# A change to a kernel

A Trainium2 kernel in raw Bass. Each change is traced through the code before it is run; then its result is given, and at the end why.

## The inputs

From the reference program:

~~~python
D_MODEL = 1024
BATCH = 1
SEQ = 512
DEPTH = 2
CHUNK = 64
N_MIXERS = 4
Q_BLOCK = 128
EPS = 1e-6
NEG_INF = -1e30
CONV_WIDTH = 3
MLA_HEADS = 16
MLA_Q_LORA = 256
MLA_KV_LORA = 256
MLA_NOPE = 64
MLA_ROPE = 32
MLA_V = 64
ROPE_THETA = 10000.0
GMLP_BLOCK = 128
GMLP_HALF = 2 * D_MODEL
GMLP_GROUPS = 8
GMLP_GC = GMLP_HALF // GMLP_GROUPS
SWA_WINDOW = 128
WIN_CHUNKS = SWA_WINDOW // CHUNK
WIN_KEYS = WIN_CHUNKS * CHUNK
SWA_Q_HEADS = 16
SWA_KV_HEADS = 4
SWA_GROUP = SWA_Q_HEADS // SWA_KV_HEADS
SWA_HD = 64
REL_BUCKETS = 32
REL_MAX_DIST = 128
FFN_HIDDEN = ((8 * D_MODEL + 3 * 256 - 1) // (3 * 256)) * 256
kernel_name = "hybrid_chunk_causal_interleaved_trunk"
_drawn_inputs = setup_inputs
def setup_inputs(seed: int = 0) -> dict:
    key = jax.random.key(seed)
    ks = iter(jax.random.split(key, 40))
    f32 = jnp.float32
    def w(shape, fan_in):
        return jax.random.normal(next(ks), shape, f32) * fan_in ** -0.5
    def gain(shape):
        return 1.0 + 0.05 * jax.random.normal(next(ks), shape, f32)
    na, nb, ncm, nd = (n_layers_of(m) for m in range(N_MIXERS))
    d = D_MODEL
    return {
        "x": jax.random.normal(next(ks), (BATCH, SEQ, d), f32),
        "norm_mix_g": gain((DEPTH, d)),
        "norm_ffn_g": gain((DEPTH, d)),
        "ffn_w_gate": w((DEPTH, d, FFN_HIDDEN), d),
        "ffn_w_up": w((DEPTH, d, FFN_HIDDEN), d),
        "ffn_w_down": w((DEPTH, FFN_HIDDEN, d), FFN_HIDDEN),
        "final_norm_g": gain((d,)),
        "rel_bias": 0.5 * jax.random.normal(next(ks), (REL_BUCKETS, SWA_Q_HEADS), f32),
        "conv_w_in": w((na, d, 3 * d), d),
        "conv_w": w((na, CONV_WIDTH, d), CONV_WIDTH),
        "conv_w_out": w((na, d, d), d),
        "mla_w_dq": w((nb, d, MLA_Q_LORA), d),
        "mla_q_norm_g": gain((nb, MLA_Q_LORA)),
        "mla_w_uq": w((nb, MLA_Q_LORA, MLA_HEADS * (MLA_NOPE + MLA_ROPE)), MLA_Q_LORA),
        "mla_w_dkv": w((nb, d, MLA_KV_LORA + MLA_ROPE), d),
        "mla_kv_norm_g": gain((nb, MLA_KV_LORA)),
        "mla_w_ukv": w((nb, MLA_KV_LORA, MLA_HEADS * (MLA_NOPE + MLA_V)), MLA_KV_LORA),
        "mla_w_o": w((nb, MLA_HEADS * MLA_V, d), MLA_HEADS * MLA_V),
        "gmlp_w_in": w((ncm, d, 2 * GMLP_HALF), d),
        "gmlp_ln_g": gain((ncm, GMLP_HALF)),
        "gmlp_ln_b": 0.02 * jax.random.normal(next(ks), (ncm, GMLP_HALF), f32),
        "gmlp_w_s": w((ncm, GMLP_GROUPS, GMLP_BLOCK, GMLP_BLOCK), GMLP_BLOCK),
        "gmlp_b_s": gain((ncm, GMLP_GROUPS, GMLP_BLOCK)),
        "gmlp_w_out": w((ncm, GMLP_HALF, d), GMLP_HALF),
        "swa_w_qkv": w((nd, d, (SWA_Q_HEADS + 2 * SWA_KV_HEADS) * SWA_HD), d),
        "swa_sinks": jax.random.normal(next(ks), (nd, SWA_Q_HEADS), f32),
        "swa_w_o": w((nd, SWA_Q_HEADS * SWA_HD, d), SWA_Q_HEADS * SWA_HD),
    }
def setup_inputs(seed=0):
    import zlib
    import numpy as np
    out = dict(_drawn_inputs(seed))
    spreads = {}
    factors = {'mla_q_norm_g': 8.0, 'mla_kv_norm_g': 8.0}
    for name, (base, spread) in spreads.items():
        noise = np.random.default_rng([zlib.crc32(name.encode()), seed]).standard_normal(out[name].shape)
        drawn = base * np.exp(spread * noise) if base else spread * noise
        out[name] = __import__('jax').numpy.asarray(drawn.astype(out[name].dtype))
    for name, factor in factors.items():
        out[name] = (out[name] * factor).astype(out[name].dtype)
    return out
~~~

## The kernel

This version passes the check below. Parts that the changes do not touch are left out, as marked.

~~~python
from contextlib import ExitStack
import concourse.bass as bass
from concourse import mybir
F32 = mybir.dt.float32
F32R = mybir.dt.float32r
ACT = mybir.ActivationFunctionType
ALU = mybir.AluOpType
ds = bass.ds
P = 128
EPS = 1e-6
X_BANK, X_BANKS = 3, 4
STAT_BANK = 7
OPS = 7
X_OF = [0, 1, 2, 3, 5, 4, 6]
def make_plan():
# ... lines 16 to 25 left out
    last, count = {}, {}
    banks = []
    for name, (ub, n, unit_slots, tb, tile_banks) in shape.items():
        plan["unit0"][name] = len(slots)
        plan["tile0"][name] = len(banks)
        for i in range(n):
            for u in range(ub):
                s, v = unit_slots[u], len(slots)
                slots.append(s)
                prev_unit.append(last.get(s))
                count[s] = count.get(s, 0) + 1
                nth.append(count[s])
                last[s] = v
# ... lines 39 to 44 left out
    after, trigger = {}, -1
    for w, p in enumerate(prev_unit):
        trigger = max(trigger, -1 if p is None else p)
        after.setdefault(trigger, []).append(w)
    plan.update(slots=slots, prev_unit=prev_unit, nth=nth, prev_tile=prev_tile, after=after,
                units=len(slots), tiles=len(banks))
    return plan
def trunk_kernel(nc, w, consts, out):
    x_dram = w["x"].rearrange("b s d -> (b s) d")
    out_dram = out.rearrange("b s d -> (b s) d")
    S, D = x_dram.shape
    F = w["ffn_w_gate"].shape[2]
    DC = D // P
    FC = F // P
# ... lines 59 to 81 left out
    with ExitStack() as ctx:
# ... lines 83 to 86 left out
        def place(name, dims, dt, offset=None):
# ... lines 88 to 91 left out
            if offset is None:
# ... lines 93 to 115 left out
        _, TMP, TMP_END = place("tmp_region", [P, 3848], F32)
# ... lines 117 to 130 left out
        w_sum, _, e = place("w_sum", [P, 4, S], F32, TMP)
# ... lines 132 to 189 left out
        sq_back = chain_rest
        x_front, _, e2 = place("x_front", [P, 2, 3, N], F32R, SIDE + KP * S * 4)
        assert e2 <= XG
        gained, _, e = place("gained", [P, S], F32, e)
        assert e <= TMP_END
        low, sums, rec = (small[:, 8 * n:8 * n + 8].rearrange("p (b j) -> p b j", b=2) for n in range(3))
        inv_col, minus_inv = small[:, 0:TB], small[:, 4:4 + TB]
        ss_right, ss_left, part_c = small[:, 8:8 + TB], small[:, 16:16 + TB], small[:, 24:24 + TB]
        root_c, inv_c = small[:, 32:32 + TB], small[:, 40:40 + TB]
        ps = ctx.enter_context(nc.psum_tensor("ps", [P, 8, 512], F32))
        def sem(name):
            return ctx.enter_context(nc.semaphore(name))
        ident_in, tables_in, mix_in, gain_in = sem("ident_in"), sem("tables_in"), sem("mix_in"), sem("gain_in")
        x_in = [sem(f"x_in{c}") for c in range(4)]
        raw_in = [sem(f"raw_in{s}") for s in range(4)]
        w_hi, w_lo, w_used = sem("w_hi"), sem("w_lo"), sem("w_used")
        front_hi, front_lo = sem("front_hi"), sem("front_lo")
        mean_set, z_pad, gain_turned, gain_ready = sem("mean_set"), sem("z_pad"), sem("gain_turned"), sem("gain_ready")
        x_turned, x_copied, sq_other, sq_rest = sem("x_turned"), sem("x_copied"), sem("sq_other"), sem("sq_rest")
        tile_free = sem("tile_free")
        x_hi, x_lo = sem("x_hi"), sem("x_lo")
        sq_zero, sq_new, sq_added = sem("sq_zero"), sem("sq_new"), sem("sq_added")
        sum_hi_done, sum_lo_done = sem("sum_hi_done"), sem("sum_lo_done")
        stat_done, root_done, inv_done = sem("stat_done"), sem("root_done"), sem("inv_done")
        conv_step, y_new, y_hi, y_lo = sem("conv_step"), sem("y_new"), sem("y_hi"), sem("y_lo")
        inv_spread, inv_picked, gain_row_in = sem("inv_spread"), sem("inv_picked"), sem("gain_row_in")
        chain_in = [sem(f"chain_in{j}") for j in range(3)]
        side_in = [sem(f"side_in{j}") for j in range(3)]
        own_in = [sem(f"own_in{j}") for j in range(3)]
        chain_added = [sem(f"chain_added{j}") for j in range(3)]
        side_added = [sem(f"side_added{j}") for j in range(3)]
        dw_hi, dw_lo, dw_used = sem("dw_hi"), sem("dw_lo"), sem("dw_used")
        dx_sum, dx_hi, dx_lo = sem("dx_sum"), sem("dx_hi"), sem("dx_lo")
        h_turned, h_copied, tile_done = sem("h_turned"), sem("h_copied"), sem("tile_done")
        added, squared, part_done, gained_done = sem("added"), sem("squared"), sem("part_done"), sem("gained_done")
        root_of, inv_of = sem("root_of"), sem("inv_of")
        h_new, back_turned, back_squared = sem("h_new"), sem("back_turned"), sem("back_squared")
# ... lines 227 to 233 stand in the diff
        rope_step, k_rope_done = sem("rope_step"), sem("k_rope_done")
        lat_sq, lat_added, ms_done, lat_scaled = sem("lat_sq"), sem("lat_added"), sem("ms_done"), sem("lat_scaled")
        log_done, lat_eps_done = sem("log_done"), sem("lat_eps_done")
        lat_hi, lat_lo = sem("lat_hi"), sem("lat_lo")
        k_prod, k_out, v_prod, v_out = sem("k_prod"), sem("k_out"), sem("v_prod"), sem("v_out")
        k_rope_in, q_tables_in = sem("k_rope_in"), sem("q_tables_in")
        q_prod, q_nope, q_rot = sem("q_prod"), sem("q_nope"), sem("q_rot")
        q_rope_in = [sem(f"q_rope_in{pair}") for pair in range(PAIRS)]
        s_prod, s_read, exp_done = sem("s_prod"), sem("s_read"), sem("exp_done")
        rec_done, p_ready, p_turned = sem("rec_done"), sem("p_ready"), sem("p_turned")
        pt_front, pt_back, pv_done = sem("pt_front"), sem("pt_back"), sem("pv_done")
        o_hi, o_lo = sem("o_hi"), sem("o_lo")
        inv_ready = sem("inv_ready")
        stored = sem("stored")
        out_final = [sem("out_final_ve"), sem("out_final_sc")]
        passed = {e.engine: sem(f"passed_{n}") for n, e in (("sp", nc.sync), ("pool", nc.gpsimd), ("dve", nc.vector))}
        def wait(eng, semaphore, value):
            if isinstance(value, int) and value <= 0:
                return
            eng.wait_ge(semaphore, value)
        def wait_apart(eng, semaphore, value):
            wait(eng, semaphore, value)
            if not isinstance(value, int):
                eng.sem_inc(passed[eng.engine], 1)
        def chunked(m):
            return m.rearrange("(c p) n -> p c n", p=P)
        conv_in, conv_out = chunked(w["conv_w_in"][0]), chunked(w["conv_w_out"][0])
        w_dq, w_uq = chunked(w["mla_w_dq"][0]), chunked(w["mla_w_uq"][0])
        w_dkv, w_ukv, w_o = chunked(w["mla_w_dkv"][0]), chunked(w["mla_w_ukv"][0]), chunked(w["mla_w_o"][0])
        gates = [chunked(w["ffn_w_gate"][l]) for l in range(2)]
        ups = [chunked(w["ffn_w_up"][l]) for l in range(2)]
        downs = [chunked(w["ffn_w_down"][l]) for l in range(2)]
        EVERY = (0, 1)
        def last_square(i):
            if i == 0:
                return sq_sum[:, :]
            return gained[:, :] if i == DC - 1 else sq_back[:, (i - 1) % 4 if i < 4 else i - 4, :]
        BACK, BACK_BANK = [4, 5, 6, 7, 0, 1, 2, 3], [2, 3, 4, 5, 6, 7, 2, 3]
        PRODUCTS = [
            ("A11", "chain", 0, True, (0, 1), 0, inv_col),
# ... lines 274 to 277 left out
            ("A12", "own", 6, True, (0, 1), 0, inv_col),
# ... lines 279 to 283 left out
        def hid_block(name, g):
            k0, n = GROUPS_K[g]
            odd, half = {"A11": (0, 0), "A12": (1, 0), "A21": (0, 1), "A22": (1, 1)}[name]
# ... lines 287 to 307 left out
        def w_slot(n, part):
            pos, u = divmod(n, 6)
            k0, count = UNITS[u]
            if pos == LAST_P and u >= 3:
                return w_in_side[:, part, k0 - 6:k0 - 6 + count, :]
            return wgt[:, part, n % 4, 0:count * S].rearrange("p (k m) -> p k m", m=S)
# ... lines 314 to 328 left out
        def down_w_lo(eng, l, n):
            pos, u = divmod(n, 6)
            eng.wait_ge(dw_hi, W_NS * l + UNIT_NO[n])
            nc.vector.tensor_tensor(w_slot(n, 1), w_buffer(PRODUCTS[pos][1], u), w_slot(n, 0).bitcast(F32),
                                    ALU.subtract).then_inc(dw_lo, 1)
        def down_x_sum(eng, l, pos, g):
            if PRODUCTS[pos][0] != "sum":
                return
            if pos == 1:
                eng.wait_ge(op_used, 2 * OPS * PAIRS_F * (l + 1))
                eng.wait_ge(h_new, PAIRS_F * l + sum(GROUPS_K[g]))
                a, b, op = hid_block("A21", g), hid_block("A22", g), ALU.subtract
            else:
                eng.wait_ge(dx_lo, X_NS * l + 3 * (pos - 1) + g + 1)
                a, b, op = {2: (sum_block(g), hid_block("A11", g), ALU.subtract),
                            3: (hid_block("A12", g), sum_block(g), ALU.add),
                            4: (hid_block("A11", g), hid_block("A21", g), ALU.subtract)}[pos]
            nc.vector.tensor_tensor(sum_block(g), a, b, op).then_inc(dx_sum, 1)
        def down_x_hi(eng, l, pos, g):
            if pos == 0:
                eng.wait_ge(h_new, PAIRS_F * l + sum(GROUPS_K[g]))
                if g == 2:
                    eng.wait_ge(op_used, 2 * OPS * PAIRS_F * (l + 1))
# ... lines 352 to 356 left out
        def down_x_lo(eng, l, pos, g):
            eng.wait_ge(dx_hi, X_NS * l + 3 * pos + g + 1)
            nc.vector.tensor_tensor(x_slot(g)[:, 1], x_source(pos, g), x_slot(g)[:, 0].bitcast(F32),
                                    ALU.subtract).then_inc(dx_lo, 1)
# ... lines 361 to 372 left out
        def unit_numbers(name, i, u):
            ub, n, slots, _, _ = shape[name]
            if isinstance(i, int):
# ... lines 376 to 382 left out
        def load_unit(eng, name, i, u):
            v, s, prev, _ = unit_numbers(name, i, u)
            src, n, width = source(name, i, u)
            if prev is not None:
# ... lines 387 to 389 left out
        def split_parts(name, s, n, width, part):
            dst, src = part[:, s, :], raw[:, s, 0:n * width]
# ... lines 392 to 401 left out
        def unit_hi(eng, name, i, u):
# ... lines 403 to 405 left out
            if prev is not None:
# ... lines 407 to 416 left out
        def unit_lo(eng, name, i, u):
# ... lines 418 to 424 left out
            for (dst, src), (hi, _) in zip(split_parts(name, s, n, width, wgt_lo),
                                           split_parts(name, s, n, width, wgt_hi)):
                ins = nc.vector.tensor_tensor(dst, src, hi.bitcast(F32), ALU.subtract)
            ins.then_inc(w_lo, 1)
        def prepare(eng, make, name, i, u):
            ub, n, slots, _, _ = shape[name]
            if isinstance(i, int):
                for v in plan["after"].get(U0[name] + ub * i + u, []):
# ... lines 433 to 436 left out
        def product(acc, wh, wl, xh, xl, first, last):
            nc.tensor.matmul(acc, wh, xh, start=first, stop=False)
            nc.tensor.matmul(acc, wh, xl, start=False, stop=False)
            return nc.tensor.matmul(acc, wl, xh, start=False, stop=last)
        def tile_wait(eng, name, i, t):
            _, _, _, tb, banks = shape[name]
            if isinstance(i, int):
                prev = plan["prev_tile"][T0[name] + tb * i + t]
                if prev is not None:
# ... lines 446 to 448 left out
        def chunk_products(name, i, u, ks, ready, ready0, bank=None):
            pe = nc.tensor
            v, s, _, _ = unit_numbers(name, i, u)
            if ks[0] == 0:
                if bank is None:
# ... lines 454 to 457 left out
            hi, lo = (xg_hi, xg_lo) if ready is x_lo else (hid_hi, hid_lo)
            acc = ps[:, shape[name][4][u] if bank is None else bank, :]
            for k in ks:
                if isinstance(i, int) and i == 0 and u == 0:
                    pe.wait_ge(ready, ready0 + k + 1)
                if isinstance(v, int) and v < 2 and k == DC // 2:
# ... lines 464 to 470 left out
        def first_two(name, ready, ready0, norm=None):
# ... lines 472 to 474 left out
            if norm is not None:
# ... lines 476 to 484 left out
        def mean_rows(part):
            nc.tensor.matmul(ps[:, STAT_BANK, :], mean[:, :], part, start=True, stop=True).then_inc(stat_done, 1)
# ... lines 487 to 500 left out
            nc.scalar.activation(inv[:, :], ps[:, STAT_BANK, :], ACT.Ln, bias=small[:, 48:49]).then_inc(log_done, 1)
            eng.wait_ge(log_done, n + 1)
            nc.scalar.activation(inv[:, :], inv[:, :], ACT.Exp, scale=-0.5).then_inc(inv_ready, 1)
        Q_BANK = [6, 7, 3, 6, 7, 3, 6, 7, 6, 7, 6, 7]
        def q_bank(g, t):
            return Q_BANK[3 * g + t]
        def v_count(n):
            return n + 1 - (n + 1) // TB
        PAIRS_F = FC // 2
        def group_no(l, i, par):
            return i * 2 + (2 * PAIRS_F * l + par)
        def op_no(l, i, par, p):
            return i * (2 * OPS) + (2 * OPS * PAIRS_F * l + OPS * par + p)
        def after(l, i, par):
            if par == 0:
                return l, i, 1
            return l, i + 1, 0
        def blocks(par):
            even, odd = pair_raw[:, par, 0:DC:2, :], pair_raw[:, par, 1:DC:2, :]
            return {"A11": even[:, :, P:2 * P], "A12": odd[:, :, P:2 * P],
                    "A21": even[:, :, 0:P], "A22": odd[:, :, 0:P]}
        def wide(part, n):
            return part[:, n, :].rearrange("p (c m) -> p c m", m=P)
        def part_of(par, part):
            b = blocks(par)
            if part == 0:
                return slice(0, 1), b["A11"].unsqueeze(1)
            if part == 1:
                return slice(1, 4), w_sum[:, 0:3, :].rearrange("p n (c m) -> p n c m", m=P)
            if part == 2:
                return slice(5, 6), w_sum[:, 3:4, :].rearrange("p n (c m) -> p n c m", m=P)
            return slice(4, 7, 2), pair_raw[:, par, 1:DC:2, :].rearrange("p c (n m) -> p n c m", m=P)[:, ::-1]
        PART_SIZE, PART_DONE, USED_BEFORE = [1, 3, 1, 2], [1, 4, 5, 7], [1, 4, 6, 7]
        READY = [1, 4, 4, 4, 7, 5, 7]
        def four(part):
            return part.rearrange("p n (c m) -> p n c m", m=P)
        def make_op_hi(eng, l, i, par, part):
            if part in (0, 3):
# ... lines 539 to 545 stand in the diff
            wait(eng, op_hi, op_no(l, i, par, 0) + PART_DONE[part])
            slots, src = part_of(par, part)
            nc.vector.tensor_tensor(four(op_w_lo[:, slots, :]), src, four(op_w_hi[:, slots, :]).bitcast(F32),
                                    ALU.subtract).then_inc(op_lo, PART_SIZE[part])
        block = ctx.enter_context(nc.Block())
        @block.sync
        def _(sp):
            def load_x(c):
                n = D // 4
                sp.dma_start(x_nat[:, :, c * n:(c + 1) * n],
                             x_dram.rearrange("(t p) d -> p t d", p=P)[:, :, c * n:(c + 1) * n]).then_inc(x_in[c], 16)
            sp.dma_start(ident, consts[:, 0:P]).then_inc(ident_in, 16)
            load_x(0)
            load_unit(sp, "conv_in", 0, 0)
            load_x(1)
            load_unit(sp, "conv_in", 0, 1)
            load_x(2)
            load_x(3)
            def load_group(l, i, par):
                if isinstance(i, int):
                    sp.wait_ge(w_lo, U0[("conv_out", "mla_out")[l]] + 6 + 2 * par)
                else:
                    wait_apart(sp, op_lo, op_no(l, i, par, 0) - OPS)
                m = (gates, ups)[par][l]
                sp.dma_start(pair_raw[:, par, :, :], m[:, :, ds(i * (2 * P), 2 * P)]).then_inc(pair_in[par], 16)
            def load_down(l):
                for u in range(6):
                    if u % 2 == 0:
                        sp.wait_ge(op_lo, op_no(l, PAIRS_F - 1, 1, 0) + (0, OPS, OPS)[u // 2])
                    sp.dma_start(w_buffer("chain", u), down_rows(l, u, 0, 0)).then_inc(chain_in[u // 2], 16)
                sp.wait_ge(op_used, 2 * OPS * PAIRS_F * (l + 1))
                for u in range(6):
                    if u % 2 == 0:
                        sp.wait_ge(dw_used, USED_NS * l + 6 + u + 4)
                    sp.dma_start(w_buffer("side", u), down_rows(l, u, 1, 1)).then_inc(side_in[u // 2], 16)
                for u in range(6):
                    sp.wait_ge(dx_sum, SUM_NS * l + 9 + (1, 1, 2, 2, 3, 3)[u])
                    sp.dma_start(w_buffer("own", u), down_rows(l, u, 1, 0)).then_inc(own_in[u // 2], 16)
# ... lines 584 to 591 left out
            for name in shape:
# ... lines 593 to 611 left out
                if name in ("conv_out", "mla_out"):
# ... lines 613 to 615 left out
                    with sp.Fori(1, PAIRS_F) as i:
# ... lines 617 to 622 left out
                    sp.wait_ge(out_final[1], t - 1)
                sp.dma_start(out_dram[t * P:(t + 1) * P, :], o_nat[:, t, :]).then_inc(stored, 16)
            sp.wait_ge(stored, 16 * TB)
        def latents(pool):
            pool.wait_ge(tile_done, 2)
            pool.dma_start(mask[:, :], consts[:, P:P + S]).then_inc(tables_in, 16)
            for n, table in enumerate((k_own, k_other)):
                pool.dma_start(table[:, :], consts[:, P + (n + 3) * S:P + (n + 4) * S]).then_inc(tables_in, 16)
            for n, table in enumerate((q_cos, q_sin)):
                pool.dma_start(table[:, :], consts[:, P + (n + 1) * S:P + (n + 2) * S]).then_inc(q_tables_in, 16)
        @block.gpsimd
        def _(pool):
            nc.gpsimd.memset(mean[:, :], 1.0 / D).then_inc(mean_set, 1)
            nc.gpsimd.memset(small[:, :], EPS).then_inc(mean_set, 1)
            nc.gpsimd.memset(z[:, 0:2], 0.0).then_inc(z_pad, 1)
            def load_gains(row, g):
                n = g.shape[0]
                pool.dma_start(gain_rows[row:row + n, :], g).then_inc(gain_in, 16)
            load_gains(rows["ffn0"], w["norm_ffn_g"].rearrange("l (r c) -> (l r) c", c=P))
            load_gains(rows["final"], w["final_norm_g"].rearrange("(r c) -> r c", c=P))
            load_gains(rows["tap0"], w["conv_w"].rearrange("a t (r c) -> (a t r) c", c=P))
            load_gains(rows["q_norm"], w["mla_q_norm_g"].rearrange("a (r c) -> (a r) c", c=P))
            load_gains(rows["kv_norm"], w["mla_kv_norm_g"].rearrange("a (r c) -> (a r) c", c=P))
            def add_square(m):
                pool.wait_ge(x_copied, m + 1)
                wait(pool, sq_added, m)
                nc.gpsimd.tensor_tensor(sq[:, :], xT[:, m, :], xT[:, m, :], ALU.mult).then_inc(sq_new, 1)
                pool.wait_ge(sq_new, m + 1)
                pool.wait_ge(sq_zero, 1)
                nc.gpsimd.tensor_tensor(sq_sum[:, :], sq_sum[:, :], sq[:, :], ALU.add).then_inc(sq_added, 1)
            def weight_sums(l, i, par):
                b = blocks(par)
                done = i * 4 + (4 * PAIRS_F * l + 2 * par)
                free = op_no(l, i, par, 0) - OPS
                wait(pool, pair_in[par], i * 16 + 16 * (PAIRS_F * l + 1))
                if not isinstance(free, int) or free >= 0:
                    wait(pool, op_lo, free + 4)
                    wait(pool, sum_done, done)
# ... lines 661 to 669 stand in the diff
                        weight_sums(l, i, par)
            nc.gpsimd.memset(sq_sum[:, :], 0.0).then_inc(sq_zero, 1)
            for m in range(X_POOL):
                add_square(m)
            def normalise(hd):
                par = hd % 2
                for n, js in enumerate(((3, 1), (2, 0))):
                    pool.wait_ge(rec_done, 2 * hd + n + 1)
                    for j in js:
                        blk = prob[:, par, L_OFF[j]:L_OFF[j] + (j + 1) * P]
                        ins = nc.gpsimd.tensor_scalar(blk, blk, rec[:, par, j:j + 1], 1.0, ALU.mult, ALU.mult)
                ins.then_inc(p_ready, 1)
            def o_weights_lo(u):
                v, s, _, _ = unit_numbers("mla_out", 0, u)
                pool.wait_ge(w_hi, v + 1)
                if u == 0:
                    pool.wait_ge(w_lo, v)
                nc.gpsimd.tensor_tensor(wgt_lo[:, s, :], raw[:, s, :], wgt_hi[:, s, :].bitcast(F32),
                                        ALU.subtract).then_inc(w_lo, 1)
            def down_sums(l):
                for pos, buffer, odd, half in ((1, "chain", 0, 1), (2, "chain", 1, 1), (4, "side", 0, 1), (6, "chain", 1, 0)):
                    if pos == 6 and l:
                        pool.dma_start(gain_row[:, :], w["final_norm_g"].unsqueeze(0).broadcast_to([P, D])
                                       ).then_inc(gain_row_in, 16)
                    for u in range(6):
                        pool.wait_ge(dw_lo, W_NS * l + UNIT_NO[6 * (2 if pos == 6 else pos - 1) + u])
                        pool.dma_start(w_buffer(buffer, u), down_rows(l, u, odd, half), accum_op=ALU.add
                                       ).then_inc({"chain": chain_added, "side": side_added}[buffer][u // 2], 16)
            weight_sums(0, 0, 0)
            ffn(0)
            down_sums(0)
            latents(pool)
            for hd in range(HEADS):
                normalise(hd)
                if hd % 2 and 3 <= hd // 2 < 7:
                    o_weights_lo(hd // 2 - 3)
            weight_sums(1, 0, 0)
            ffn(1)
            down_sums(1)
        @block.scalar
        def _(sc):
# ... lines 711 to 765 left out
            def x_op_hi_of(l, c, step, first, last):
                sc.wait_ge(t_new, DC * 2 * l + 4 * c + (1, 3, 4)[step])
                nc.scalar.activation(x_op_hi[:, c, first:last, :], stage[:, first + 1:last + 1, :],
# ... lines 769 to 796 left out
            def ffn(l, n_root):
                def copy_u2(g, op0, bank):
                    wait(sc, op_used, op0 + 3)
                    wait(sc, w_u3_done, g)
                    nc.scalar.activation(u2, ps[:, bank, 0:N], ACT.Copy).then_inc(u2_done, 1)
                def group(i, par, first=False):
                    g, op0 = group_no(l, i, par), op_no(l, i, par, 0)
                    nxt = after(l, i, par)
                    wait(sc, op_used, op0 + 1)
# ... lines 806 to 809 left out
                    make_op_hi(sc, *nxt, 0)
# ... lines 811 to 814 left out
                    for part in range(1, 4):
                        wait(sc, op_used, op0 + USED_BEFORE[part])
                        make_op_hi(sc, *nxt, part)
                        if par and part == 1:
                            wait(sc, gate_new, i + (PAIRS_F * l + 1))
                            nc.scalar.activation(gate, gate, ACT.Silu).then_inc(act_done, 1)
                def down_group():
                    i = PAIRS_F - 1
                    g, op0 = group_no(l, i, 1), op_no(l, i, 1, 0)
                    sc.wait_ge(op_used, op0 + 1)
                    sc.wait_ge(s1_read, g)
                    nc.scalar.activation(s1[:, :], ps[:, 4, 0:N], ACT.Copy).then_inc(s1_done, 1)
                    sc.wait_ge(op_used, op0 + 2)
# ... lines 828 to 830 left out
                    sc.wait_ge(gate_new, PAIRS_F * l + i + 1)
                    nc.scalar.activation(gate, gate, ACT.Silu).then_inc(act_done, 1)
                    down_x_hi(sc, l, 0, 1)
                    sc.wait_ge(op_used, op0 + 4)
                    down_w_hi(sc, l, 1)
                    sc.wait_ge(op_used, op0 + 6)
                    down_w_hi(sc, l, 2)
                    sc.wait_ge(op_used, op0 + OPS)
# ... lines 839 to 842 left out
                with sc.Fori(1, PAIRS_F - 1) as i:
                    for par in range(2):
                        group(i, par)
                group(PAIRS_F - 1, 0)
# ... lines 847 to 1031 left out
        def _(ve):
# ... lines 1033 to 1037 left out
            for m in range(DC):
                ve.wait_ge(x_hi, m + 1)
                nc.vector.scalar_tensor_tensor(xg_lo[:, m, :], ps[:, X_BANK + m % X_BANKS, :],
                                               gain[:, rows["mix0"] + m:rows["mix0"] + m + 1],
                                               xg_hi[:, m, :].bitcast(F32), ALU.mult, ALU.subtract).then_inc(x_lo, 1)
                if m in (0, 3):
                    u = m // 3
                    ve.wait_ge(front_hi, u + 1)
                    nc.vector.tensor_tensor(wgt_lo[:, u, 0:512], raw[:, u, 0:512], wgt_hi[:, u, 0:512].bitcast(F32),
                                            ALU.subtract).then_inc(front_lo, 1)
                    ve.wait_ge(w_hi, u + 1)
                    nc.vector.tensor_tensor(wgt_lo[:, u, 512:1024], raw[:, u, 512:1024],
                                            wgt_hi[:, u, 512:1024].bitcast(F32), ALU.subtract).then_inc(w_lo, 1)
                elif m == 6:
                    unit_lo(ve, *plan["home"][2])
            for n, part in enumerate((x_r, y)):
# ... lines 1054 to 1056 left out
                nc.vector.tensor_tensor(c_r[:, :], c_r[:, :], part[:, :], ALU.add).then_inc(sq_rest, 1)
# ... lines 1058 to 1065 left out
            nc.vector.tensor_tensor(sum_lo[:, :], c_r[:, :], sum_hi[:, :].bitcast(F32), ALU.subtract).then_inc(sum_lo_done, 1)
# ... lines 1067 to 1070 left out
            def conv_body(i, first=False, bank=0):
# ... lines 1072 to 1078 left out
                wait(ve, tile_free, i * 3 + (T0["conv_in"] + 2))
                nc.vector.tensor_tensor(z[:, 2:S + 2], c_r[:, :], x_r[:, :], ALU.mult).then_inc(conv_step, 1)
                wait(ve, conv_step, step + 1)
                nc.vector.tensor_scalar(cv[:, :], z[:, 2:S + 2], gain[:, ds(i + rows["tap2"], 1)], None,
                                        ALU.mult).then_inc(conv_step, 1)
                wait(ve, conv_step, step + 2)
                nc.vector.scalar_tensor_tensor(x_r[:, :], z[:, 1:S + 1], gain[:, ds(i + rows["tap1"], 1)], cv[:, :],
                                               ALU.mult, ALU.add).then_inc(conv_step, 1)
                wait(ve, conv_step, step + 3)
                nc.vector.scalar_tensor_tensor(cv[:, :], z[:, 0:S], gain[:, ds(i + rows["tap0"], 1)], x_r[:, :],
                                               ALU.mult, ALU.add).then_inc(conv_step, 1)
                prepare(ve, unit_lo, "conv_in", i, 1 + int(first))
                wait(ve, w_used, unit + 3)
                nc.vector.tensor_tensor(c_r[:, :], ps[:, bank + 2, :], inv[:, :], ALU.mult).then_inc(tile_free, 1)
                wait(ve, tile_free, i * 3 + (T0["conv_in"] + 3))
                wait(ve, conv_step, step + 4)
                nc.vector.tensor_tensor(y[:, :], c_r[:, :], cv[:, :], ALU.mult).then_inc(y_new, 1)
                wait(ve, y_hi, i + 1)
                nc.vector.tensor_tensor(chunk(hid_lo, i), y[:, :], chunk(hid_hi, i).bitcast(F32),
                                        ALU.subtract).then_inc(y_lo, 1)
                if not first:
                    prepare(ve, unit_lo, "conv_in", i, 2)
            conv_body(0, first=True)
            conv_body(1, bank=X_BANK)
            with ve.Fori(2, DC - 1) as i:
                conv_body(i)
            conv_body(DC - 1)
            def first_sums(l):
                b = blocks(1)
                done = 4 * PAIRS_F * l + 2
                ve.wait_ge(pair_in[1], 16 * (PAIRS_F * l + 1))
                ve.wait_ge(op_lo, op_no(l, 0, 1, 0) - OPS + 4)
                ve.wait_ge(sum_done, done)
                nc.vector.tensor_tensor(wide(w_sum, 0), b["A21"], b["A22"], ALU.add).then_inc(sum_done, 1)
                third_sum(l, 0, 1)
                ve.wait_ge(sum_done, done + 1)
                nc.vector.tensor_tensor(wide(w_sum, 1), wide(w_sum, 0), b["A11"], ALU.subtract).then_inc(sum_done, 1)
            def third_sum(l, i, par):
# ... lines 1117 to 1127 stand in the diff
            def x_op_lo_of(l, c, step, first, last):
                ve.wait_ge(x_op_split, 12 * l + 3 * c + step + 1)
                nc.vector.tensor_tensor(x_op_lo[:, c, first:last, :], stage[:, first + 1:last + 1, :],
                                        x_op_hi[:, c, first:last, :].bitcast(F32), ALU.subtract).then_inc(x_op_done, 1)
            def out_body(name, i):
                l = int(name == "mla_out")
                for u in range(4):
                    m = 4 * i + u
                    c = m // 2
                    t0 = DC * 2 * l + 4 * c
                    def weights(m):
                        if 0 <= m < 4:
                            unit_lo(ve, name, 1, m)
                        elif m >= 4:
                            make_op_lo(ve, l, 0, 0, m - 4)
                    def add_square():
                        if m:
                            n0 = squares_before(2 * l + 1)
                            ve.wait_ge(sq_new, SQ_NEW[l] + m)
                            ve.wait_ge(sq_added, n0 + m)
                            nc.vector.tensor_tensor(sq_sum[:, :], sq_sum[:, :], sq[:, :], ALU.add).then_inc(sq_added, 1)
                    residual(m, u, U0[name] + m + 1)
                    weights(m - 1)
                    ve.wait_ge(xg_new, DC * l + m + 1)
                    if m % 2 == 0:
                        nc.vector.tensor_tensor(stage[:, 2, :], stage[:, 0, :], stage[:, 1, :],
                                                ALU.subtract).then_inc(t_new, 1)
                        if m == 4:
                            third_sum(l, 0, 0)
                            fourth_sum(l, 0, 0)
                        add_square()
                        x_op_lo_of(l, c, 0, 0, 2)
                    else:
                        ve.wait_ge(t_new, t0 + 1)
                        nc.vector.tensor_tensor(stage[:, 3, :], stage[:, 5, :], stage[:, 2, :],
                                                ALU.subtract).then_inc(t_new, 1)
                        nc.vector.tensor_tensor(stage[:, 4, :], stage[:, 5, :], stage[:, 0, :],
                                                ALU.subtract).then_inc(t_new, 1)
                        ve.wait_ge(t_new, t0 + 2)
                        nc.vector.tensor_tensor(stage[:, 7, :], stage[:, 6, :], stage[:, 3, :],
                                                ALU.subtract).then_inc(t_new, 1)
                        x_op_lo_of(l, c, 1, 2, 4)
                        add_square()
                        x_op_lo_of(l, c, 2, 4, 7)
                        if m == DC - 1:
                            weights(m)
            out_body("conv_out", 0)
            out_body("conv_out", 1)
            def ffn(l, n_inv):
# ... lines 1177 to 1183 stand in the diff
                    def weights(part):
                        if nxt is not None:
                            make_op_lo(ve, *nxt, part)
                        else:
                            down_w_lo(ve, l, part)
                    early = first and par == 0
                    if early:
                        first_sums(l)
                    weights(0)
                    if nxt is not None:
                        fourth_sum(*nxt)
                    else:
                        down_x_lo(ve, l, 0, 0)
                    wait(ve, op_used, op0 + 5)
                    wait(ve, s1_done, g + 1)
                    if not par:
                        wait(ve, h_new, i + PAIRS_F * l)
                    if early:
                        nc.vector.tensor_tensor(to[:, 3, 0:P], ps[:, b0 + 1, 0:P], s1[:, 0:P], ALU.add).then_inc(c11_done, 1)
                        nc.vector.tensor_tensor(to[:, 3, P:N], ps[:, b0 + 1, P:N], s1[:, P:N], ALU.add).then_inc(s1_read, 1)
                        nc.vector.tensor_tensor(u2, ps[:, b0 + 1, N:S], s1[:, :], ALU.add).then_inc(u2_done, 1)
                        weights(1)
                    else:
                        nc.vector.tensor_tensor(to[:, 3, :], ps[:, b0 + 1, 0:N], s1[:, :], ALU.add).then_inc(s1_read, 1)
                        weights(1)
                        wait(ve, s1_read, g + 1)
                        nc.vector.tensor_tensor(to[:, 3, :], ps[:, b0 + 1, N:S], to[:, 3, :], ALU.add).then_inc(c11_done, 1)
                    wait(ve, u2_done, g + 1)
                    if not early and not (last and par):
                        nc.vector.tensor_tensor(u2, ps[:, b0, N:S], u2, ALU.add).then_inc(u2_full, 1)
                        wait(ve, u2_full, g - 2 * l)
                    nc.vector.tensor_tensor(w_u3[:, :, :], ps[:, b0 + 2, :].rearrange("p (h n) -> p h n", h=2),
                                            u2.unsqueeze(1).broadcast_to([P, 2, N]), ALU.add).then_inc(w_u3_done, 1)
                    if nxt is None:
                        down_x_lo(ve, l, 0, 1)
                    else:
                        weights(2)
                    wait(ve, op_used, op0 + 7)
                    wait(ve, w_u3_done, g + 1)
                    if early:
                        ve.wait_ge(s1_read, g + 1)
                    wait(ve, c11_done, g + 1)
                    nc.vector.tensor_tensor(to[:, 2, :], ps[:, b0 + 3, N:S], w_u3[:, 0, :], ALU.add).then_inc(c12_done, 1)
                    nc.vector.tensor_tensor(to[:, 0:2, :], ps[:, b0 + 2:b0 + 4, 0:N],
                                            w_u3[:, 1, :].unsqueeze(1).broadcast_to([P, 2, N]),
# ... lines 1229 to 1236 stand in the diff
                    wait(ve, set_read, g + 1)
                    if par:
                        wait(ve, act_done, i + (PAIRS_F * l + 1))
                        nc.vector.tensor_tensor(pair, pair, gate, ALU.mult).then_inc(h_new, 1)
                    else:
                        wide_gate = gate.rearrange("p (a h) n -> p a (h n)", a=2)
                        nc.vector.tensor_tensor(wide_gate, wide_gate, inv[:, :].unsqueeze(1).broadcast_to([P, 2, S]),
                                                ALU.mult).then_inc(gate_new, 1)
                for par in range(2):
                    group(0, par, first=True)
                with ve.Fori(1, PAIRS_F - 1) as i:
                    for par in range(2):
                        group(i, par)
                for par in range(2):
                    group(PAIRS_F - 1, par, last=True)
            def add_product(l, pos, tiles=EVERY):
                _, _, bank, _, ts, half, scale = PRODUCTS[pos]
                if pos == 0:
                    if l:
                        ve.wait_ge(h_copied, DC)
                    ve.wait_ge(inv_picked, 2 * l + 2)
                else:
                    ve.wait_ge(added, 8 * l + pos)
                for a in tiles:
                    t = ts[a]
                    if pos == LAST_P:
                        ve.wait_ge(tile_done, 2 * l + a + 1)
                    else:
                        ve.wait_ge(dw_used, USED_NS * l + 6 * (pos + 1))
                    out_half = o_nat[:, t, half * S:(half + 1) * S]
                    if l == 0 and pos in (0, 1, 2, LAST_P):
                        ins = nc.vector.tensor_scalar(out_half, ps[:, bank + a, :], scale[:, t:t + 1], None, ALU.mult)
                    else:
                        ins = nc.vector.scalar_tensor_tensor(out_half, ps[:, bank + a, :], scale[:, t:t + 1], out_half,
                                                             ALU.mult, ALU.add)
                ins.then_inc(added, 1)
            def down(l):
                down_w_lo(ve, l, 2)
# ... lines 1275 to 1308 left out
            def back_lo(i):
                m = BACK[i]
                ve.wait_ge(x_hi, DC + i + 1)
                nc.vector.scalar_tensor_tensor(xg_lo[:, m, :], xT[:, m, :],
                                               gain[:, rows["mix1"] + m:rows["mix1"] + m + 1],
                                               xm_hi[:, m, :].bitcast(F32), ALU.mult, ALU.subtract).then_inc(x_lo, 1)
# ... lines 1315 to 1354 left out
            def latent_lo(k, g):
                c_ = (c_kv, c_q)[k]
                for c in range(LC):
                    n = LC * k + c
                    ve.wait_ge(lat_hi, n + 1)
                    nc.vector.scalar_tensor_tensor(hid_lo[:, LAT + n, :], c_[:, c, :],
                                                   gain[:, rows[g] + c:rows[g] + c + 1],
                                                   hid_hi[:, LAT + n, :].bitcast(F32), ALU.mult,
                                                   ALU.subtract).then_inc(lat_lo, 1)
# ... lines 1364 to 1366 left out
            nc.vector.tensor_tensor(sum_lo[:, :], sq_sum[:, :], sum_hi[:, :].bitcast(F32), ALU.subtract).then_inc(sum_lo_done, 1)
# ... lines 1368 to 1403 left out
            nc.vector.tensor_tensor(lat_sum_lo[:, :], lat_square[:, 0, :], lat_sum_hi[:, :].bitcast(F32),
                                    ALU.subtract).then_inc(sum_lo_done, 1)
# ... lines 1406 to 1461 left out
            def head_out(pair):
                ve.wait_ge(o_hi, pair + 1)
                nc.vector.tensor_tensor(hid_lo[:, pair, :], ps[:, 6 + pair % 2, :], hid_hi[:, pair, :].bitcast(F32),
                                        ALU.subtract).then_inc(o_lo, 1)
# ... lines 1466 to 1520 left out
        def _(pe):
# ... lines 1522 to 1610 left out
            def seven_product(l, i, par, p, ks, first=False, last=False):
                bank, half = ((0, 0), (2, 0), (1, 1) if first else (0, 0), (2, 1), (1, 0), (3, 1), (3, 0))[p]
                g = group_no(l, i, par)
                if ks[0] == 0:
                    wait(pe, op_lo, op_no(l, i, par, 0) + READY[p])
# ... lines 1616 to 1621 left out
                if p == 4 and not first:
# ... lines 1623 to 1629 left out
                    ins.then_inc(op_used, 1)
                    return
                if p == 2 and last:
# ... lines 1633 to 1638 left out
                    ins.then_inc(op_used, 1)
                    return
                if p == 2 and not first:
# ... lines 1642 to 1648 left out
                    ins.then_inc(op_used, 1)
# ... lines 1650 to 1656 left out
                if ks[-1] == DC // 2 - 1:
                    ins.then_inc(op_used, 1)
            def seven_phase(l, norm):
# ... lines 1660 to 1677 left out
                with pe.Fori(1, PAIRS_F - 1) as i:
# ... lines 1679 to 1681 left out
                for par in range(2):
                    for p in range(OPS):
                        seven_product(l, PAIRS_F - 1, par, p, quarters, last=par == 1)
                pe.wait_ge(set_read, group_no(l, PAIRS_F - 1, 0) + 1)
# ... lines 1686 to 1692 left out
            def down_term(pos, u, k, a):
# ... lines 1694 to 1697 left out
                xh, xl = (x_slot(g)[:, part, at, tok] for part in range(2))
                wh, wl = (w_slot(n, part)[:, k - UNITS[u][0], :] for part in range(2))
# ... lines 1700 to 1716 left out
            def down(l):
                for pos in range(LAST_P):
                    if pos == 1:
                        pe.wait_ge(h_new, PAIRS_F * (l + 1))
# ... lines 1721 to 1808 left out
            def lat(part, n):
                return part[:, LAT + n, :]
# ... lines 1811 to 1842 left out
            for half in range(2):
                units = [U0["kv_up"] + 2 * half + n for n in range(2)]
                slot = plan["slots"][units[0]]
                for pair in range(4):
# ... lines 1847 to 1857 left out
                    for c in range(LC):
# ... lines 1859 to 1861 left out
                        wh, wl = (part[:, s, col:col + P] for part in (wgt_hi, wgt_lo))
# ... lines 1863 to 1867 left out
                for b in range(TB):
# ... lines 1869 to 1874 left out
                    for c in range(LC):
                        vh, vl = (part[:, slot:slot + 2, 512 + c * 256:768 + c * 256] for part in (wgt_hi, wgt_lo))
# ... lines 1877 to 1991 left out
~~~

## The check

Each version is built for the chip and then run in the instruction-level simulator with its race detector on. The run must end, and the outputs must be finite and agree with the reference within bounds. A version can fail by a data race, a semaphore race, a deadlock, NaN or inf, wrong values, a read of memory that it has not written, or a refusal by the build. The simulator fills memory that was never written with NaN and refuses most reads of bytes that still belong to an earlier tile.

## Change 1, to the kernel above

~~~diff
--- before.py
+++ after.py
@@ -227,7 +227,8 @@
         x_back = sem("x_back")
         xg_new, t_new, x_op_split, x_op_done = sem("xg_new"), sem("t_new"), sem("x_op_split"), sem("x_op_done")
         pair_in = [sem("pair_in_gate"), sem("pair_in_up")]
-        sum_done, sum_ve, op_hi, op_lo, op_used = sem("sum_done"), sem("sum_ve"), sem("op_hi"), sem("op_lo"), sem("op_used")
+        sum_done, sum_third, sum_fourth = sem("sum_done"), sem("sum_third"), sem("sum_fourth")
+        op_hi, op_lo, op_used = sem("op_hi"), sem("op_lo"), sem("op_used")
         s1_done, s1_read, w_u3_done, c12_done = sem("s1_done"), sem("s1_read"), sem("w_u3_done"), sem("c12_done")
         c11_done, u2_done, u2_full = sem("c11_done"), sem("u2_done"), sem("u2_full")
         set_read, gate_new, act_done, res_new = sem("set_read"), sem("gate_new"), sem("act_done"), sem("res_new")
@@ -539,7 +540,7 @@
                 wait(eng, pair_in[par], i * 16 + 16 * (PAIRS_F * l + 1))
             else:
                 wait(eng, sum_done, i * 4 + (4 * PAIRS_F * l + 2 * par + 2))
-                wait(eng, sum_ve, i * 4 + (4 * PAIRS_F * l + 2 * par + part))
+                wait(eng, sum_third if part == 1 else sum_fourth, group_no(l, i, par) + 1)
             slots, src = part_of(par, part)
             nc.scalar.activation(four(op_w_hi[:, slots, :]), src, ACT.Copy).then_inc(op_hi, PART_SIZE[part])
         def make_op_lo(eng, l, i, par, part):
@@ -661,9 +662,10 @@
                 nc.gpsimd.tensor_tensor(wide(w_sum, 0), b["A21"], b["A22"], ALU.add).then_inc(sum_done, 1)
                 if not isinstance(free, int) or free >= 0:
                     wait(pool, op_lo, free + 4)
-                    wait(pool, sum_ve, done)
+                    wait(pool, sum_fourth, group_no(l, i, par))
                 wait(pool, sum_done, done + 1)
                 nc.gpsimd.tensor_tensor(wide(w_sum, 1), wide(w_sum, 0), b["A11"], ALU.subtract).then_inc(sum_done, 1)
+                nc.gpsimd.tensor_tensor(wide(w_sum, 2), b["A11"], b["A21"], ALU.subtract).then_inc(sum_third, 1)
             def ffn(l):
                 with pool.Fori(1, PAIRS_F) as i:
                     for par in range(2):
@@ -1117,11 +1119,13 @@
                 b = blocks(par)
                 wait(ve, pair_in[par], i * 16 + 16 * (PAIRS_F * l + 1))
                 wait(ve, op_lo, op_no(l, i, par, 0) - OPS + 4)
-                nc.vector.tensor_tensor(wide(w_sum, 2), b["A11"], b["A21"], ALU.subtract).then_inc(sum_ve, 1)
+                if l or par:
+                    wait(ve, sum_third, group_no(l, i, par))
+                nc.vector.tensor_tensor(wide(w_sum, 2), b["A11"], b["A21"], ALU.subtract).then_inc(sum_third, 1)
             def fourth_sum(l, i, par):
                 wait(ve, sum_done, i * 4 + (4 * PAIRS_F * l + 2 * par + 2))
                 wait(ve, op_lo, op_no(l, i, par, 0) - OPS + 5)
-                nc.vector.tensor_tensor(wide(w_sum, 3), blocks(par)["A12"], wide(w_sum, 1), ALU.subtract).then_inc(sum_ve, 1)
+                nc.vector.tensor_tensor(wide(w_sum, 3), blocks(par)["A12"], wide(w_sum, 1), ALU.subtract).then_inc(sum_fourth, 1)
             def residual(m, bank, used):
                 wait(ve, w_used, used)
                 nc.vector.tensor_tensor(chunk(xT, m), ps[:, bank, :], chunk(xT, m), ALU.add).then_inc(tile_free, 1)
@@ -1177,7 +1181,6 @@
                 def group(i, par, first=False, last=False):
                     g, op0 = group_no(l, i, par), op_no(l, i, par, 0)
                     nxt = None if last and par else after(l, i, par)
-                    then = None if last else after(*nxt)
                     b0 = 4 * par
                     pair = hid[:, ds(i * 2, 2), :].rearrange("p a (h n) -> p (a h) n", h=2)
                     to = pair if par else gate
@@ -1229,8 +1232,6 @@
                                             ALU.add).then_inc(set_read, 1)
                     if nxt is not None:
                         weights(3)
-                    if then is not None:
-                        third_sum(*then)
                     if first and par == 0:
                         ve.wait_ge(inv_ready, n_inv + 1)
                     wait(ve, c12_done, g + 1)
~~~

### Trace

1. The hunks in order.
 - Semaphores: `sum_ve` goes; `sum_third` and `sum_fourth` come.
 - `make_op_hi`: part 1 waits on `sum_third`, part 2 on `sum_fourth`, each for `group_no(l, i, par) + 1`.
 - `weight_sums` (gpsimd): the wait before sum 1 becomes `sum_fourth >= group_no`, and a third sum, a subtraction into `w_sum` slot 2, is added, incrementing `sum_third`.
 - `third_sum` (vector): a wait `sum_third >= group_no` under `if l or par`; the increment goes to `sum_third`.
 - `fourth_sum`: the increment goes to `sum_fourth`.
 - `ffn` on vector: `then` and `third_sum(*then)` are removed.

2. Are all the names and operands legal? Every printed use of `sum_ve` is replaced. The net semaphore growth is one. The new gpsimd instruction reads `b["A11"]` and `b["A21"]`, both views of `pair_raw`, and writes `wide(w_sum, 2)`. These are SBUF operands of the same [P, 4, 128] shape as the two sums before it, and no PSUM is touched. This closes.

3. Count of `sum_fourth`. `out_body` runs `fourth_sum(l, 0, 0)` at `m == 4`, and each vector group with a next one runs `fourth_sum(*nxt)`. For l = 0, group 0 gives 1, group 1 (from `group(0, 0)`) gives 2, and group 2 (i=1, par=0) gives 3. The pool waits for `group_no` = 2 before overwriting `w_sum` slot 1 for group 2, so group 1's fourth sum has read slot 1. ScalarE's part 2 of group g waits for g + 1. Only VectorE increments this semaphore, once per group, with the last group of l = 0 bringing it to 2*PAIRS_F, and group 0 of l = 1 giving 2*PAIRS_F + 1. This closes.

4. Who now produces slot 2 for each group? Old code: `out_body` for (l,0,0), `first_sums` for (l,0,1), and `third_sum(*then)` for i >= 1, beginning with (l,1,0) from `group(0, 0)`.
 New code: the pool's `ffn` loop `with pool.Fori(1, PAIRS_F) as i` covers i = 1 to PAIRS_F - 1 with both pars, which replaces `then` exactly. `first_sums` still covers (l,0,1).
 For (l,0,0) there are two sources. The pool body calls `weight_sums(0, 0, 0)` and `weight_sums(1, 0, 0)`, and the new line in `weight_sums` carries no condition. `out_body` still has `if m == 4:` `third_sum(l, 0, 0)`. So (l,0,0) appears to be written twice.

5. Is the double write ordered for l = 0? Pool, `weight_sums(0, 0, 0)`: `free` = 0 - 7 = -7, so both guarded blocks are skipped. It waits for `pair_in[0] >= 16`, writes slot 0 (`sum_done` 1), waits for `sum_done >= 1`, writes slot 1 (`sum_done` 2), then writes slot 2 (`sum_third`).
 Vector, `third_sum(0, 0, 0)`: `pair_in[0] >= 16`; the `op_lo` wait is for -7 + 4 = -3, which `wait` drops; `if l or par` is false. It then writes slot 2 and increments `sum_third`.
 Could an earlier wait on either side order them? The pool's chain to its slot 2 write holds only `pair_in[0]` and its own `sum_done`; nothing of VectorE's slot 2 write reaches it. In the other direction, VectorE's write is issued before `fourth_sum`'s `sum_done >= 2`, and even that value comes from the pool's slot 1 write, which precedes its slot 2 write. So two engines write the same bytes of `w_sum` with nothing between them. The Trainium skill's overview says that engines run independent streams and that unsynchronised access to the same memory is a hazard. Both write the same A11 - A21, but the accesses still race.

6. Does the reader suffer as well? ScalarE's `make_op_hi(sc, 0, 0, 0, 1)` waits for `sum_done >= 2` and `sum_third >= 1`, then reads `w_sum[:, 0:3, :]`. VectorE can issue its third sum as soon as the gate load has landed, while the pool still has slots 0 and 1 to compute. `sum_third` = 1 then comes from VectorE, and `sum_done` = 2 comes just before the pool starts slot 2. ScalarE may read slot 2 during the pool's write. This is a second race on the same bytes.

7. Count of `sum_third` afterwards. Group 0 leaves it at 2, not 1. Group 1: `third_sum(0, 0, 1)` waits for 1 and raises it to 3. ScalarE's wait for group 1 is 2, already met by group 0; but `sum_done >= 4` follows VectorE's slot 1 sum, issued after the third.
 Group 2 is on the pool: slot 1 gives `sum_done` = 6, then slot 2 is written. ScalarE waits for `sum_done >= 6` and `sum_third >= 3`, and the latter is already true from group 1. It may read slot 2 before or during the pool's write, hence an old A11 - A21. A middle trip i has the same offset of one, and after `weight_sums(1, 0, 0)` the offset is two. So wrong values are possible later.

8. Does l = 1 order its double write? `third_sum(1, 0, 0)` waits for `sum_third >= 2*PAIRS_F`. The pool's write of (1,0,0) has no wait on VectorE's. With the surplus increment from l = 0 the wait is met one early. The pair is again unordered.

9. Does anything stop for ever? Each wait on `sum_third` is for `group_no` or `group_no + 1`, and the counts only run ahead. Each `sum_fourth` value has its producer. The pool's slot 2 overwrite for i >= 1 follows `op_lo >= free + 4`, by which the previous group's part 1 lo split has read slots 0 to 2. The reload of `pair_raw` for i >= 1 also waits on `op_lo`. No hang is seen.

10. Weighing. The first fault met is at group (0,0,0) of layer 0: gpsimd and VectorE both write `w_sum` slot 2 unordered, on every schedule. The surplus `sum_third` increment arises from the same pair. Stale operands come later. The forecast is a failure, first as a data race on `w_sum`.

Verdict before the run: it fails with a data race (chance of passing: 4 in 100).

### Result

The version failed with a data race.

~~~text
RaceCondition: Single-core race (core 0)
WRITE(w_sum_77) without proper synchronization with prior op WRITE(w_sum_77) which is Pool instruction #27, but this WRITE is only synchronized with Pool instructions through #24.
Prior Instruction I-450 :  PL TensorTensor out=[dt.float32@w_sum_77_set+1024:[[2048, 128], [1, 512]]] in=[dt.float32@pair_raw_74_set+128:[[4096, 128], [512, 4], [1, 128]], dt.float32@pair_raw_74_set:[[4096, 128], [512, 4], [1, 128]]] op=AluOpType.subtract  update:S[sum_third]++1
Current Instruction I-2421 : DVE TensorTensor wait:S[pair_in_gate]>=16 out=[dt.float32@w_sum_77_set+1024:[[2048, 128], [1, 512]]] in=[dt.float32@pair_raw_74_set+128:[[4096, 128], [512, 4], [1, 128]], dt.float32@pair_raw_74_set:[[4096, 128], [512, 4], [1, 128]]] op=AluOpType.subtract  update:S[sum_third]++1
~~~

## Trying a fix

Step 5 found this fault: I-450, Pool instruction #27, is the unguarded third sum in `weight_sums(0, 0, 0)`; DVE's I-2421 is `third_sum(0, 0, 0)`, synchronized only through Pool #24. Guarding the Pool line keeps one producer per group and cures step 7's surplus counts.

~~~diff
--- before.py
+++ after.py
@@ -666,5 +666,6 @@
                 wait(pool, sum_done, done + 1)
                 nc.gpsimd.tensor_tensor(wide(w_sum, 1), wide(w_sum, 0), b["A11"], ALU.subtract).then_inc(sum_done, 1)
-                nc.gpsimd.tensor_tensor(wide(w_sum, 2), b["A11"], b["A21"], ALU.subtract).then_inc(sum_third, 1)
+                if not isinstance(i, int):
+                    nc.gpsimd.tensor_tensor(wide(w_sum, 2), b["A11"], b["A21"], ALU.subtract).then_inc(sum_third, 1)
             def ffn(l):
                 with pool.Fori(1, PAIRS_F) as i:
~~~

Both direct calls pass integer 0, so VectorE alone makes groups 0 and 1 of each layer and gpsimd makes every loop group. `sum_third` then rises once per group, and `third_sum(1, 0, 0)` waits for all 2*PAIRS_F. At the handover to gpsimd, `op_lo >= free + 4` orders the write and the increment after VectorE's. The remaining risk is a hidden reader or buffer in left-out lines, or a race on the two-producer semaphore; both look small. Chance of passing: 88 in 100.

The patched version passed the check.

The run confirms that the guard cures the race: the patched version passed, though it was not run on a chip. It adds no wait. It gives up only gpsimd's third sum for group (l, 0, 0) of each layer, which VectorE already makes; the sums of the `Fori` groups stay on gpsimd. The printed lines show no other place to mend. The pass does not measure how wrong the surplus counts would have made the values.

## Why change 1 failed

The check's message gives the rule: a write must be ordered after the prior write to the same bytes, even when both store the same value. Before the change `third_sum` on VectorE was the only writer of `w_sum` slot 2, and the `op_lo` waits protected the slot.

On a chip the two reported writes store equal values. The surplus increment does harm, though: ScalarE's wait of 3 for group 2 is already met, and `sum_done` = 6 precedes Pool's slot 2 write, so a stale or partly written sum can be read (not run).

The trace in hindsight. The forecast was right. Steps 4 and 5 decided it, finding the very pair printed.

Step 5 is false in "holds only `pair_in[0]` and its own `sum_done`": Pool first runs `add_square`, with waits on `x_copied`, `sq_zero`, `sq_new` and `sq_added`. None of them is tied to VectorE's slot 2 write.

Step 6 names too few conditions in "as soon as the gate load has landed": at `m == 4` VectorE has also passed `w_used >= U0[name] + 5` and `xg_new >= 5`.

The surplus counts of steps 7 and 8 recount correctly, but the failing run stopped at the first race and did not reach their effects; the patched version lacks them. Step 9's remark on reloading `pair_raw` uses the printed `load_group`, but its calls are partly left out.

To carry over. When a producer moves to another engine through a helper shared by peeled and looped calls, list the writer of each group, the peeled ones included. Check that each group has one writer, or writers ordered one after the other, and that it increments the semaphore as often as the counted waits assume.
